# A change to a kernel

A Trainium2 kernel in raw Bass. Each change is traced through the code before it is run; then its result is given, and at the end why.

## The inputs

From the reference program:

~~~python
D_MODEL = 1024
BATCH = 1
SEQ = 1024
DEPTH = 1
DEC_BATCH = 8
DEC_SEQ = 16
PAST_LEN = 128
CHUNK = 64
EPS = 1e-6
NEG_INF = -1e30
GDN_HEADS = 4
GDN_DK = 128
GDN_DV = 128
GDN_CONV = 4
GDN_QK = GDN_HEADS * GDN_DK
GDN_V = GDN_HEADS * GDN_DV
GDN_CONV_CH = 2 * GDN_QK + GDN_V
SWA_HEADS = 4
SWA_KV_HEADS = 2
SWA_GROUP = SWA_HEADS // SWA_KV_HEADS
SWA_HD = 64
WINDOW = 128
WIN_CHUNKS = WINDOW // CHUNK
SWA_Q = SWA_HEADS * SWA_HD
SWA_KV = SWA_KV_HEADS * SWA_HD
SC_WIDTH = 256
SC_CONV = 3
MEM_TOKENS = 256
MEM_HEADS = 4
MEM_HD = D_MODEL // MEM_HEADS
D_FF = 2816
FFN_CONV = 3
IN_SIZES = (GDN_CONV_CH, GDN_V, GDN_HEADS, GDN_HEADS, SWA_Q, SWA_KV, SWA_KV, SC_WIDTH, SC_WIDTH, SC_WIDTH)
D_IN = GDN_CONV_CH + GDN_V + 2 * GDN_HEADS + SWA_Q + 2 * SWA_KV + 3 * SC_WIDTH
MIX_WIDTH = GDN_V + SWA_Q + SC_WIDTH
kernel_name = "hymba_gdn_swa_shortconv_streaming_step"
~~~

The reference program's inputs, by name, type and shape:

~~~text
x_prompt: float32 [1, 1024, 1024]
x_sample: float32 [8, 16, 1024]
mem_prompt: float32 [1, 256, 1024]
state_gdn: float32 [1, 8, 4, 128, 128]
state_gdn_conv: float32 [1, 8, 3, 1536]
cache_swa_k: float32 [1, 8, 128, 2, 64]
cache_swa_v: float32 [1, 8, 128, 2, 64]
state_sc_conv: float32 [1, 8, 2, 256]
cache_mem_k: float32 [1, 8, 256, 4, 256]
cache_mem_v: float32 [1, 8, 256, 4, 256]
state_ffn_conv: float32 [1, 8, 2, 5632]
norm_mix_g: float32 [1, 1024]
w_in: float32 [1, 1024, 3336]
w_gdn_conv: float32 [1, 4, 1536]
gdn_a_log: float32 [1, 4]
gdn_dt_bias: float32 [1, 4]
gdn_norm_g: float32 [1, 128]
swa_q_norm_g: float32 [1, 64]
swa_k_norm_g: float32 [1, 64]
swa_sinks: float32 [1, 4]
w_sc_conv: float32 [1, 3, 256]
w_o: float32 [1, 1024, 1024]
norm_mem_g: float32 [1, 1024]
mem_in_norm_g: float32 [1, 1024]
w_mq: float32 [1, 1024, 1024]
w_mk: float32 [1, 1024, 1024]
w_mv: float32 [1, 1024, 1024]
mem_q_norm_g: float32 [1, 256]
mem_k_norm_g: float32 [1, 256]
w_mo: float32 [1, 1024, 1024]
norm_ffn_g: float32 [1, 1024]
w_up: float32 [1, 1024, 5632]
w_ffn_conv: float32 [1, 3, 5632]
w_down: float32 [1, 2816, 1024]
~~~

## The kernel

This version passes the check below. Parts that the changes do not touch are left out, as marked.

~~~python
from contextlib import ExitStack
import concourse.bass as bass
from concourse import mybir
F32 = mybir.dt.float32
F32R = mybir.dt.float32r
ALU = mybir.AluOpType
ACT = mybir.ActivationFunctionType
AX = mybir.AxisListType
P = 128
D = 1024
KD = D // P
TP = 1024
NB, TB = 8, 16
TS = NB * TB
T = TP + TS
NT = T // P
PT = TP // P
NP = 3
TC = T // NP
PP = TP - 2 * TC
# ... lines 21 to 26 left out
FF = 2816
NF = FF // P
MEM = 256
SWA_HD = 64
V_MIX, V_MEM, V_MIN, V_FFN, V_MQ, V_GN, V_SQ, V_SK, V_GC, V_SC, V_FC = 0, 8, 16, 24, 32, 34, 35, 36, 37, 85, 91
# ... lines 32 to 34 left out
def xp_sample(buf, w, lo, n):
    s = TB + w - 1
    a = TP + w - 1
    return buf[:, a:a + NB * s].rearrange("p (b s) -> p b s", s=s)[:, :, lo:lo + n]
def seqs(ap):
    return ap.rearrange("p (b s) -> p b s", s=TB)
# ... lines 41 to 53 left out
    def sem(self, name):
        return self.stack.enter_context(self.nc.semaphore(name))
# ... lines 56 to 62 left out
    def sem(self, name):
        s = super().sem(name)
        self.sems.append(s)
        return s
# ... lines 67 to 83 left out
def setup(nc, C, A, ffn_old, ahead):
    with C.phase() as ph:
# ... lines 86 to 90 left out
        ffn_banks = ph.psum("ffn_old_t", [P, 2, 22, 16])
        loaded, ffn_landed, ready, turned, ffn_turned, copied = (ph.sem(f"s0_{n}") for n in (
# ... lines 93 to 127 left out
        def _(pool):
            step = stepper(pool, pool_step)
# ... lines 130 to 151 left out
def stepper(pool, sem):
    steps = 0
    def step(ins):
# ... lines 155 to 163 left out
    step(nc.gpsimd.affine_select(out=v, in_=one, compare_op=ALU.is_ge, fill=0.0, base=0,
                                 pattern=[[-s, P // s], [0, s]], channel_multiplier=1))
    step(nc.gpsimd.affine_select(out=v, in_=v, compare_op=ALU.is_ge, fill=0.0, base=s - 1,
                                 pattern=[[s, P // s], [0, s]], channel_multiplier=-1))
def masks(nc, C, blocks, pool, sem):
    step = stepper(pool, sem)
# ... lines 170 to 174 left out
        step(nc.gpsimd.affine_select(out=C.upto[:, kind, :], in_=blocks[:, k, :], compare_op=ALU.is_ge,
                                     fill=0.0, base=0, pattern=[[1, P]], channel_multiplier=-1))
        step(nc.gpsimd.affine_select(out=C.after[:, kind, :], in_=blocks[:, k, :], compare_op=ALU.is_gt,
                                     fill=0.0, base=0, pattern=[[-1, P]], channel_multiplier=1))
    for c in range(2):
        at = slice(64 * c, 64 * c + 64)
# ... lines 181 to 188 left out
def norm_turn(nc, C, tag, src, n_tiles, gain_col, out, out_lo=None, landed=(), ahead=None, with_masks=False,
              sums=None, split_first=None, room=None):
    with C.phase() as ph:
        group = 3 if n_tiles % 3 == 0 else n_tiles
        ng = n_tiles // group
        W = group * P
# ... lines 195 to 204 left out
        banks = ph.psum(f"{tag}_banks", [P, 4, 512])
        blocks = room[:, 7 * D:7 * D + 7 * P].rearrange("p (k c) -> p k c", k=7) if with_masks else None
        summed, rooted, inverted, scaled, turned, high, low = (
# ... lines 208 to 220 left out
        def _(act):
# ... lines 222 to 234 left out
            def turned_out(g):
                for k in range(KD):
                    i = g * KD + k
                    act.wait_ge(turned, i + 1)
                    nc.scalar.activation(out[:, k, g * W:g * W + W], banks[:, i % 4, 0:W], ACT.Copy,
                                         scale=C.vec[:, gain_col + k:gain_col + k + 1]).then_inc(high, 1)
# ... lines 241 to 246 left out
        def _(dve):
            def scale(g):
# ... lines 249 to 279 left out
class NormParts:
    GROUP, RING = 3, 4
    def __init__(self, nc, C, ph, tag, src, sums, gain_col, hi, lo, xn, banks):
        self.nc, self.C, self.src, self.sums, self.gain_col = nc, C, src, sums, gain_col
        self.hi, self.lo, self.banks = hi, lo, banks
        self.xn = xn.rearrange("p (i t d) -> p i t d", i=2, t=self.GROUP)
        self.root, self.inv = (ph.sb(f"{tag}_{n}", [P, NT]) for n in ("root", "inv"))
        self.rooted, self.inverted, self.scaled, self.turned, self.high, self.low = (
            ph.sem(f"{tag}_{n}") for n in ("rooted", "inverted", "scaled", "turned", "high", "low"))
# ... lines 289 to 295 left out
    def scale(self, dve, g):
# ... lines 297 to 315 left out
        k, cols, bank, gain = self.part(i)
# ... lines 317 to 319 left out
        k, cols, bank, gain = self.part(i)
# ... lines 321 to 343 left out
class FeatureWeights:
# ... lines 345 to 347 left out
        self.hi, self.lo = (C.sb(f"{tag}_w_{n}", [P, 2, KD, P], F32R, side="right") for n in ("hi", "lo"))
        self.landed = [C.sem(f"{tag}_w_landed{r}") for r in range(self.RING)]
        self.high, self.split = C.sem(f"{tag}_w_high"), C.sem(f"{tag}_w_split")
        self.dram = w_dram.rearrange("(k p) c -> p k c", p=P)
        self.columns = columns
    def load(self, sp, n):
        at = 0
# ... lines 355 to 390 left out
    tiles += [("conv", HEADS * j + h, [(512 * j + P * h, P)]) for j in (1, 0, 2) for h in range(HEADS)]
# ... lines 392 to 398 left out
GROUPS = ((PT, NT), (0, 4), (4, PT))
# ... lines 400 to 408 left out
class Blocks:
    def __init__(self, room):
# ... lines 411 to 414 left out
        self.xp = part(0, 2 * xp_len(4)).rearrange("p (a b) -> p a b", a=2)
        at = 2 * xp_len(4)
# ... lines 417 to 419 left out
        self.tail = part(at + 320, 54).rearrange("p (a b) -> p a b", a=2)
# ... lines 421 to 431 left out
def in_projection(nc, C, A, O, M, hi, lo, weights, spill, scratch):
# ... lines 433 to 435 left out
    at = {(kind, i): n for n, (kind, i, _) in enumerate(tiles)}
# ... lines 437 to 440 left out
    convs = [(n, i) for n, (kind, i, _) in enumerate(tiles) if kind == "conv"]
# ... lines 442 to 444 left out
    with C.phase() as ph:
        w_hi, w_lo, high, split = weights.hi, weights.lo, weights.high, weights.split
        R = M["blocks"]
        xp, y, old, tail, new_s, new_p = R.xp, R.y, R.old, R.tail, R.new_s, R.new_p
# ... lines 449 to 456 left out
        g, beta, up, tail_up, bu, gc = (M[n] for n in ("g", "beta", "up", "tail", "beta_up", "gc"))
        banks = ph.psum("proj_banks", [P, NP, 512])
# ... lines 459 to 526 left out
        def _(pe):
# ... lines 528 to 534 left out
            def turn_state(m):
                W = 3 if m < 2 else 4
# ... lines 537 to 589 left out
                    if n >= 1 and tiles[n - 1][0] == "conv":
                        turn_state(padded_of["conv", tiles[n - 1][1]])
# ... lines 592 to 622 left out
        def _(act):
# ... lines 624 to 673 left out
            def copy_v(e):
                act.wait_ge(v_turned, e + 1)
                for h in range(HEADS):
                    ins = nc.scalar.activation(kv[:, 4 + h, cols_of(e)], v_bank[:, h, :], ACT.Copy,
                                               scale=beta[:, tile_of(e), h:h + 1])
# ... lines 679 to 726 left out
                if n >= 1 and tiles[n - 1][0] == "conv":
# ... lines 728 to 733 left out
        def _(pool):
            def store_state(m):
                W = 3 if m < 2 else 4
# ... lines 737 to 751 left out
            for pad in range(14):
                W = 3 if pad < 2 else 4
# ... lines 754 to 784 left out
        def _(dve):
# ... lines 786 to 792 left out
            def taps(W, pad, vec0, stride):
                nonlocal steps
                L = xp_len(W) - (W - 1)
# ... lines 796 to 808 left out
            def gather_tail(m):
                W = 3 if m < 2 else 4
# ... lines 811 to 815 left out
            def save_state(m):
                W = 3 if m < 2 else 4
# ... lines 818 to 875 left out
            def eliminate(a, b):
                L, Y = square_of(R.tri), square_of(R.sol)
                for j in range(a, b):
# ... lines 879 to 881 left out
                    now = Y[:, 0:done, j + 1:B32]
                    stepped(nc.vector.tensor_tensor(now, now, part, ALU.subtract))
            def eliminate_sample():
                H = TB
                two_l, two_y = (buf.rearrange("p (b x) -> p b x", x=528)[:, :, 0:512].rearrange("p b (c r) -> p b c r", r=B32)
                                for buf in (R.tri, R.sol))
                for j in range(H - 1):
# ... lines 889 to 893 left out
                    now = two_y[:, :, 0:done, j + 1:H]
# ... lines 895 to 973 left out
def delta_scan(nc, C, A, O, M, spill, gc_by_head, ahead):
    q, kv, beta, tail, bu, dec = M["q"], M["kv"], M["beta"], M["tail"], M["beta_up"], M["gc_pairs"]
    R = M["blocks"]
    S_TILE = PT
    N = 2 * PT
    with C.phase() as ph:
        up = ph.sb("decay_up", [P, 3, HEADS, P])
# ... lines 981 to 988 left out
        S, Sg, u = (ph.sb(n, [P, HEADS, P]) for n in ("state", "state_decayed", "u"))
# ... lines 990 to 995 left out
        banks = [ph.psum(f"gdn_bank_{n}", [P, HEADS, P]) for n in range(8)]
# ... lines 997 to 1049 left out
        def _(pe):
# ... lines 1051 to 1115 left out
            def sample_o():
                for c in range(2):
                    now, other = rows_of(c)
# ... lines 1119 to 1139 left out
            def state_update(e, c):
                n = 2 * (e - 1) + c
                now, _ = rows_of(c)
# ... lines 1143 to 1149 left out
            def outputs(e, c):
                now, other = rows_of(c)
# ... lines 1152 to 1318 left out
        def _(pool):
            def masked(g):
                lo, hi = GROUPS[g]
# ... lines 1322 to 1334 left out
            def one_wq(b):
                slot = one[:, b % 2].rearrange("p h (a c) -> p h a c", a=2)
                c, now = b // 4, slice(TB * (b % 4), TB * (b % 4) + TB)
# ... lines 1338 to 1388 left out
        def _(dve):
# ... lines 1390 to 1417 left out
            def sample_u(c):
                now, _ = rows_of(c)
# ... lines 1420 to 1430 left out
            def new_u(e, c):
                n = 2 * (e - 1) + c
                now, _ = rows_of(c)
# ... lines 1434 to 1487 left out
def attention(nc, C, tag, scale, hide, sinks, scores, sample_scores, values, dest, loads=None, buffers=None,
# ... lines 1489 to 1491 left out
    with C.phase() as ph:
# ... lines 1493 to 1638 left out
        def _(act):
# ... lines 1640 to 1648 left out
            def exponentials(t):
# ... lines 1650 to 1655 left out
                for h in range(HEADS):
                    nc.scalar.activation(p[:, i, h, :], src[:, i, h, :], ACT.Exp, bias=nm[:, i, h:h + 1],
                                         scale=factor[:, t, h:h + 1] if factor is not None else 1.0 if hide else scale,
# ... lines 1659 to 1694 left out
        for to, name in ((self.k, "cache_swa_k"), (self.v, "cache_swa_v")):
            sp.dma_start(to[:], self.A[name][0].rearrange("b k h d -> k b (h d)")).then_inc(self.landed, 16)
PAIRS, PAIR_RING, RAW_RING = 2 * KD, 5, 4
# ... lines 1698 to 1702 left out
def window_and_memory(nc, C, A, O, M, ahead):
    sq, sk, sv = M["swa_q"], M["swa_k"], M["swa_v"]
    mem, mem_v, kT, kT_scratch = M["mem"], M["mem_v"], M["mem_k_t"], M["mem_k_scratch"]
    scale = float(SWA_HD) ** -0.5
    tile_at = [NT - 1] + list(range(NT - 1))
    last = NT - 1
    with C.phase() as ph:
# ... lines 1710 to 1722 left out
        w_hi, w_lo = (ph.sb(f"mkv_w_{n}", [P, PAIR_RING, 2, 512], F32R) for n in ("hi", "lo"))
        a_hi, a_lo = (ph.sb(f"mkv_act_{n}", [P, KD, MEM], F32R) for n in ("hi", "lo"))
# ... lines 1725 to 1757 left out
        def _(sp):
# ... lines 1759 to 1770 left out
            for j, (k, v) in enumerate((("p_swa_k", "p_swa_v"), ("s_swa_k", "s_swa_v"))):
                for name, at in ((k, k_rows[:, j, :]), (v, v_rows[:, PT - 1 + j, :])):
                    sp.dma_start(O[name][0].rearrange("b t h d -> (b t) (h d)"), at).then_inc(stored, 16)
# ... lines 1774 to 1786 left out
        def _(pe):
# ... lines 1788 to 1869 left out
            def output(i):
                t = tile_at[i]
                now = pT[:, i % 2]
# ... lines 1873 to 1928 left out
        def _(dve):
# ... lines 1930 to 1936 left out
            def low(f):
# ... lines 1938 to 1940 left out
                nc.vector.scalar_tensor_tensor(a_lo[:, f, :], bank[:, MEM * j:MEM * j + MEM], C.vec[:, V_MIN + f:V_MIN + f + 1],
                                               a_hi[:, f, :].bitcast(F32), ALU.mult, ALU.subtract).then_inc(m_low, 1)
            def weights_low(j):
                dve.wait_ge(w_high, j + 1)
                nc.vector.tensor_tensor(w_lo[:, j % PAIR_RING], raw[:, j % RAW_RING], w_hi[:, j % PAIR_RING].bitcast(F32),
                                        ALU.subtract).then_inc(split_dve, 1)
            def maxima(i):
# ... lines 1948 to 1961 left out
                nc.vector.tensor_tensor(es[:, b], C.sinks[:], mx[:, b], ALU.subtract).then_inc(max_step, 1)
                nc.vector.tensor_scalar(nm[:, b], mx[:, b], -1.0, None, ALU.mult).then_inc(max_step, 1)
            def denominators(i):
                b = i % 2
                dve.wait_ge(exp_done, EXPS * (i + 1))
                nc.vector.tensor_tensor(den[:, b], den[:, b], es[:, b], ALU.add).then_inc(den_step, 1)
# ... lines 1968 to 1975 left out
            def normalize_keys():
                dve.wait_ge(k_rooted, 1)
                nc.vector.tensor_scalar(k_mean[:], k_sums[:], 1.0 / 256, EPS, ALU.mult, ALU.add).then_inc(k_refined, 1)
# ... lines 1979 to 1982 left out
                nc.vector.scalar_tensor_tensor(k_inv[:], k_step[:], 1.5, k_inv[:], ALU.add, ALU.mult).then_inc(k_refined, 1)
# ... lines 1984 to 1988 left out
            def copy_keys(n):
                dve.wait_ge(k_turned, n + 1)
                nc.vector.tensor_tensor(kT[:, 2 * n:2 * n + 2, :], work[:, (2 + n) % 4].rearrange("p (a b) -> p a b", a=2),
                                        over(C.vec[:, V_MQ:V_MQ + 2], MEM), ALU.mult).then_inc(k_copied, 1)
# ... lines 1993 to 2033 left out
        def _(act):
            def root(r):
                act.wait_ge(summed, r + 1)
                nc.scalar.activation(logs[:, r, :].rearrange("p (n c) -> p n c", n=NP), row_bank(r)[:, :, 0:TC], ACT.Ln,
                                     scale=1.0 / SWA_HD, bias=C.eps[:, 0:1]).then_inc(logged, 1)
                act.wait_ge(logged, r + 1)
                nc.scalar.activation(logs[:, r, :], logs[:, r, :], ACT.Exp, scale=-0.5).then_inc(rooted, 1)
            def high(f):
# ... lines 2042 to 2046 left out
            def weights_high(j):
# ... lines 2048 to 2051 left out
                nc.scalar.activation(w_hi[:, j % PAIR_RING], raw[:, j % RAW_RING], ACT.Copy).then_inc(w_high, 1)
            def rows_out(g):
                m, c, t = g // 4, (g // 2) % 2, g % 2
                act.wait_ge(multiplied, KD * (g + 1))
                nc.scalar.activation(outs[m][:, t, 512 * c:512 * c + 512], m_flat, ACT.Copy).then_inc(m_copied, 1)
# ... lines 2057 to 2063 left out
            def copy_turned(i):
# ... lines 2065 to 2067 left out
                nc.scalar.activation(pT[:, i % 2], t_bank, ACT.Copy).then_inc(turned_copied, 1)
            def key_lengths():
# ... lines 2070 to 2077 left out
                nc.scalar.activation(k_logs[:], k_sums[:], ACT.Ln, scale=1.0 / 256, bias=C.eps[:, 0:1]).then_inc(k_logged, 1)
                act.wait_ge(k_logged, 1)
                nc.scalar.activation(k_inv[:], k_logs[:], ACT.Exp, scale=-0.5).then_inc(k_rooted, 1)
            nc.scalar.preload_act_table_set("natural_log_exp_and_others")
            act.wait_ge(v_turned, 1)
            nc.scalar.activation(v_rows[:, 0:8, :], t_bank, ACT.Copy).then_inc(v_copied, 1)
# ... lines 2084 to 2090 left out
            nc.scalar.activation(m_logs[:], m_sums[:], ACT.Ln, scale=1.0 / D, bias=C.eps[:, 0:1]).then_inc(m_logged, 1)
            act.wait_ge(m_logged, 1)
            nc.scalar.activation(m_inv[:], m_logs[:], ACT.Exp, scale=-0.5).then_inc(m_rooted, 1)
# ... lines 2094 to 2114 left out
        def _(pool):
            def weights_low(j):
                pool.wait_ge(w_high, j + 1)
                nc.gpsimd.tensor_tensor(w_lo[:, j % PAIR_RING], raw[:, j % RAW_RING], w_hi[:, j % PAIR_RING].bitcast(F32),
                                        ALU.subtract).then_inc(split_pool, 1)
# ... lines 2120 to 2140 left out
class RowWeights:
    RING = 3
    def __init__(self, C, tag, matrices, side="left"):
# ... lines 2144 to 2146 left out
    def at(self, i):
        return self.raw[:, i % self.RING, :]
    def load(self, sp, i):
        sp.dma_start(self.at(i), self.slices[i]).then_inc(self.landed[i % self.RING], 16)
# ... lines 2151 to 2159 left out
def row_projection(nc, C, tag, actT, n_tiles, weights, out, sums, residual=None, loaded=False, squares=None, stored=None,
                   stored_too=None):
    A_RING, together = 4, 3
    with C.phase() as ph:
        w_hi, w_lo = ph.sb(f"{tag}_w_hi", [P, KD, D], F32R), ph.sb(f"{tag}_w_lo", [P, KD, D], F32R)
        a_hi, a_lo = (ph.sb(f"{tag}_act_{n}", [P, A_RING, KD, P], F32R) for n in ("hi", "lo"))
        banks = ph.psum(f"{tag}_banks", [P, 8, 512])
# ... lines 2167 to 2186 left out
        def _(pe):
            def products(n, k):
                t, half = divmod(n, 2)
                col = slice(512 * half, 512 * half + 512)
# ... lines 2191 to 2210 left out
        def _(act):
            def act_hi_part(t):
                if t >= A_RING:
                    act.wait_ge(projected, 2 * (t - A_RING + 1))
                nc.scalar.activation(a_hi[:, t % A_RING], act_tile(t), ACT.Copy).then_inc(act_high, 1)
            act_hi_part(0)
            for k in range(KD):
                weights.wait(act, k)
                nc.scalar.activation(w_hi[:, k], weights.at(k), ACT.Copy).then_inc(w_high, 1)
# ... lines 2220 to 2245 left out
        def _(dve):
# ... lines 2247 to 2250 left out
            for n in range(2 * n_tiles):
# ... lines 2252 to 2256 left out
                nc.vector.tensor_tensor(to, to, banks[:, n % 8, :], ALU.add).then_inc(freed, 1)
def query_projection(nc, C, tag, src, src_sums, gain_col, hi, lo, weights, n_tiles, out, inv_norm, beside):
    RING = weights.RING
    with C.phase() as ph:
        w_hi, w_lo, high, split = weights.hi, weights.lo, weights.high, weights.split
        banks = ph.psum(f"{tag}_banks", [P, 2 * NP, 512])
        squares = ph.sb(f"{tag}_squares", [P, 2, T])
# ... lines 2264 to 2266 left out
        norm = NormParts(nc, C, ph, f"{tag}_norm", src, src_sums, gain_col, hi, lo,
                         out[:].rearrange("p k t -> p (k t)")[:, KD * T - 6 * D:KD * T],
# ... lines 2269 to 2283 left out
        def _(pe):
# ... lines 2285 to 2291 left out
            for n in range(n_tiles):
# ... lines 2293 to 2295 left out
                for p in range(NP):
                    for k in range(KD):
                        if n == 0:
                            norm.before_product(pe, p, k)
                        for i, (w, x) in enumerate(((w_hi, hi), (w_hi, lo), (w_lo, hi))):
                            ins = nc.tensor.matmul(banks[:, (n % 2) * NP + p, 0:TC], w[:, n % 2, k, :],
                                                   x[:, k, TC * p:TC * p + TC], start=(k == 0 and i == 0),
# ... lines 2303 to 2308 left out
        def _(act):
            def weights_high(n):
# ... lines 2311 to 2313 left out
                nc.scalar.activation(w_hi[:, n % 2], weights.raw[:, n % RING], ACT.Copy).then_inc(high, 1)
# ... lines 2315 to 2317 left out
            for n in range(n_tiles):
                for p in range(NP):
                    act.wait_ge(projected, NP * n + p + 1)
                    ins = nc.scalar.activation(out[:, n, TC * p:TC * p + TC], banks[:, (n % 2) * NP + p, 0:TC], ACT.Copy)
# ... lines 2322 to 2325 left out
            nc.scalar.activation(root[:], sums[:], ACT.Sqrt, scale=1.0 / 256, bias=C.eps[:, 0:1]).then_inc(rooted, 1)
# ... lines 2327 to 2337 left out
def memory_attention(nc, C, A, qT, inv_norm, kT, v, attnT):
# ... lines 2339 to 2378 left out
    def masks(pool, B, s, first, pT):
        for n in range(first, first + NB):
            slot, b = B["masked"][:, n % 2], n % NB
            if n >= 2:
# ... lines 2383 to 2388 left out
                nc.gpsimd.memset(slot[:, :, TB * was:TB * was + TB], 0.0)
            frm = qT[:, :, TP + TB * b:TP + TB * b + TB] if pT is None else pT[:, :, TB * b:TB * b + TB]
            nc.gpsimd.tensor_copy(slot[:, :, TB * b:TB * b + TB], frm).then_inc(B["masked_ready"], 1)
# ... lines 2392 to 2413 left out
    def sample_copies(dve, B, s, o_bank):
        for m in range(HEADS * NB):
# ... lines 2416 to 2418 left out
            nc.vector.tensor_tensor(B["kbT"][:, m % 2], o_bank[:, 4 * (m % 2):4 * (m % 2) + 4, :].rearrange(
                "p (j k) c -> p j (k c)", j=2), over(C.vec[:, V_MQ:V_MQ + 2], MEM), ALU.mult).then_inc(B["k_copied"], 1)
# ... lines 2421 to 2446 left out
class FfnWeights:
    def __init__(self, C, A):
        self.raw = C.sb("up_raw", [P, 2, KD, P])
        self.d_raw = C.sb("down_raw", [P, D])
        self.hi, self.lo = (C.sb(f"up_{n}", [P, 2, KD, P], F32R) for n in ("hi", "lo"))
        self.high, self.split = ([C.sem(f"f_{n}_{s}") for s in "gv"] for n in ("w_high", "split"))
# ... lines 2453 to 2455 left out
        self.d_landed = C.sem("f_d_landed")
    def load_up(self, sp, s, f):
        sp.dma_start(self.raw[:, s], self.w_up[:, :, bass.ds(P * f + FF * s, P)]).then_inc(self.w_landed[s], 16)
    def load_down(self, sp, f):
        sp.dma_start(self.d_raw[:], self.w_down[bass.ds(P * f, P), :]).then_inc(self.d_landed, 16)
    def high_first(self, nc, act, s):
        act.wait_ge(self.w_landed[s], 16)
        nc.scalar.activation(self.hi[:, s], self.raw[:, s], ACT.Copy).then_inc(self.high[s], 1)
    def low_first(self, nc, pool):
        for s in range(2):
            pool.wait_ge(self.high[s], 1)
            nc.gpsimd.tensor_tensor(self.lo[:, s], self.raw[:, s], self.hi[:, s].bitcast(F32), ALU.subtract
                                    ).then_inc(self.split[s], 1)
    def load_first(self, sp):
        self.load_up(sp, 0, 0)
        self.load_up(sp, 1, 0)
        self.load_down(sp, 0)
def ffn(nc, C, A, O, h, hi, lo, weights):
    W = 3
    L = xp_len(W)
    LY = L - (W - 1)
    NG = 2 * NT
    with C.phase() as ph:
        raw, d_raw, w_landed, d_landed = weights.raw, weights.d_raw, weights.w_landed, weights.d_landed
        w_hi, w_lo, w_high, split = weights.hi, weights.lo, weights.high, weights.split
        d_hi, d_lo = ph.sb("down_hi", [P, D], F32R), ph.sb("down_lo", [P, D], F32R)
        xp = ph.sb("ffn_conv_in", [P, 2, L])
        room = ph.sb("ffn_room", [P, 6 * D])
# ... lines 2484 to 2489 stand in the diff
        norm = NormParts(nc, C, ph, "nf", h, C.h_sums, V_FFN, hi, lo, room[:],
                         [banks[:, n, :] for n in (3, 4, 5, 7)])
        d_bank = (2, 6, 7, 0, 1)
        up, evacuated, padded, tailed, tap0, conv = (
            [ph.sem(f"f_{n}_{s}") for s in "gv"] for n in (
                "up", "evacuated", "padded", "tailed", "tap0", "conv"))
        d_split, d_high, silued, gated, a_high, a_ready, down, added, conv_step, zeroed = (
# ... lines 2497 to 2502 stand in the diff
            (xp[0:18, s], 2) for s in (G, V)]
        slot_of = [(b, j) for b, (_, n) in enumerate(row_slots) for j in range(n)][:2 * NF // 4]
        block = ph.block()
        def cycles(engine, body):
            body(0, True, 0, True)
            body(1, True, 1, True)
            with engine.Fori(2, NF - 1) as f:
                body(f, True, 2, True)
            body(NF - 1, True, 2, False)
            body(NF, False, 2, False)
        @block.sync
        def _(sp):
            weights.load_first(sp)
            sp.dma_start(old[:], C.ffn_old).then_inc(old_landed, 16)
            def body(f, now, before, more):
                if now and before:
                    for s in (G, V):
                        sp.wait_ge(split[s], f)
                        weights.load_up(sp, s, f)
                    sp.wait_ge(d_split, f)
                    weights.load_down(sp, f)
            cycles(sp, body)
            def store_y(t):
                sp.wait_ge(added, LAST + 2 * t + 2)
                to = O["y_prompt"][0, P * t:P * t + P, :] if t < PT else O["y_sample"].rearrange("b t d -> (b t) d")
                sp.dma_start(to, h[:, t, :]).then_inc(C.y_stored, 16)
            def store_rows(b):
                buf = row_slots[b][0]
                ms = [m for m, (at, _) in enumerate(slot_of) if at == b]
                c0, cn = 512 * ms[0], 512 * len(ms)
                sp.wait_ge(copied, ms[-1] + 1)
                sp.dma_start(O["p_ffn_conv"][0, 0][:, c0:c0 + cn], buf[0:2, 0:cn]).then_inc(C.ffn_rows_stored[0], 16)
                sp.dma_start(O["s_ffn_conv"][0].rearrange("b i c -> (b i) c")[:, c0:c0 + cn], buf[2:18, 0:cn]
# ... lines 2536 to 2544 left out
        def _(pe):
            def project(s, f, before):
                pe.wait_ge(split[s], f + 1)
                if before and s == V:
                    pe.wait_ge(evacuated[V], f)
                if s == G and before >= 2:
                    pe.wait_ge(added, NG * (f - 1) - 2)
                for p in range(NP):
                    n = 0
                    for k in range(KD):
                        if s == G and not before:
                            norm.before_product(pe, p, k)
                        for wt, x in ((w_hi, hi), (w_hi, lo), (w_lo, hi)):
                            ins = nc.tensor.matmul(banks[:, NP * s + p, 0:TC], wt[:, s, k, :], x[:, k, TC * p:TC * p + TC],
                                                   start=(n == 0), stop=(n == 3 * KD - 1))
                            n += 1
                    ins.then_inc(up[s], 1)
            def turn_rows(m):
                if m >= 3:
                    pe.wait_ge(copied, m - 2)
                for j in range(4):
                    s, i = divmod(4 * m + j, NF)
                    ins = nc.tensor.transpose(banks[0:18, NP + m % 3, P * j:P * j + P], tails[:, s, i, :], C.ident[:])
                ins.then_inc(turned, 1)
            def body(f, now, before, more):
                if now:
                    project(G, f, before)
                    project(V, f, before)
                else:
                    for s in (G, V):
                        pe.wait_ge(tailed[s], NF)
                    for m in range(3):
# ... lines 2577 to 2593 stand in the diff
            norm.first_third(pe)
            cycles(pe, body)
        @block.scalar
        def _(act):
            def weights_high(s, f, before):
                act.wait_ge(w_landed[s], 16 * (f + 1))
                if before:
                    act.wait_ge(up[s], NP * f)
                nc.scalar.activation(w_hi[:, s], raw[:, s], ACT.Copy).then_inc(w_high[s], 1)
            def evacuate(s, f, before):
                if before:
                    act.wait_ge(conv[s], f)
                    act.wait_ge(tailed[s], f)
                for p in range(NP):
                    act.wait_ge(up[s], NP * f + p + 1)
                    cn = TC if p < 2 else PP
                    nc.scalar.activation(xp[:, s, W - 1 + TC * p:W - 1 + TC * p + cn], banks[:, NP * s + p, 0:cn], ACT.Copy)
                nc.scalar.activation(xp_sample(xp[:, s, :], W, W - 1, TB), seqs(banks[:, NP * s + 2, PP:TC]), ACT.Copy
                                     ).then_inc(evacuated[s], 1)
            def first_tap(s, f, before):
                act.wait_ge(evacuated[s], f + 1)
                act.wait_ge(padded[s], f + 1)
                if before:
                    act.wait_ge(gated, f)
# ... lines 2618 to 2624 stand in the diff
                    weights_high(V, f, before)
                if before:
                    act.wait_ge(conv[G], f)
                    nc.scalar.activation(y[:, G, 0:LY], y[:, G, 0:LY], ACT.Silu).then_inc(silued, 1)
                    act.wait_ge(d_landed, 16 * f)
                    if before >= 2:
                        act.wait_ge(down, NG * (f - 1))
                    nc.scalar.activation(d_hi[:], d_raw[:], ACT.Copy).then_inc(d_high, 1)
                    act.wait_ge(gated, f)
                    nc.scalar.activation(a_hi[:], a[:], ACT.Copy).then_inc(a_high, 1)
                if now:
                    evacuate(G, f, before)
# ... lines 2637 to 2650 stand in the diff
                                     ).then_inc(copied, 1)
        @block.gpsimd
        def _(pool):
            weights.low_first(nc, pool)
            nc.gpsimd.memset(xp[:, :, 0:W - 1], 0.0).then_inc(zeroed, 1)
            pool.wait_ge(zeroed, 1)
            pool.wait_ge(old_landed, 16)
            def weights_low(s, f, before):
                pool.wait_ge(w_high[s], f + 1)
                nc.gpsimd.tensor_tensor(w_lo[:, s], raw[:, s], w_hi[:, s].bitcast(F32), ALU.subtract).then_inc(split[s], 1)
            def pads(s, f, before):
                if before:
                    pool.wait_ge(conv[s], f)
                nc.gpsimd.tensor_copy(xp_sample(xp[:, s, :], W, 0, W - 1),
                                      old[:, bass.ds(f + NF * s, 1), :].rearrange("p f (b i) -> p (f b) i", b=NB)).then_inc(padded[s], 1)
            def tail(s, f):
                pool.wait_ge(evacuated[s], f + 1)
                tile = bass.ds(f, 1)
# ... lines 2669 to 2675 stand in the diff
                    pool.wait_ge(d_high, f)
                    nc.gpsimd.tensor_tensor(d_lo[:], d_raw[:], d_hi[:].bitcast(F32), ALU.subtract).then_inc(d_split, 1)
                if now:
                    pads(G, f, before)
# ... lines 2680 to 2687 stand in the diff
            def taps(s, f):
                dve.wait_ge(tap0[s], f + 1)
                for j in (1, 2):
                    col = bass.ds(f + (V_FC + 2 * NF * j + NF * s), 1)
                    ins = nc.vector.scalar_tensor_tensor(y[:, s, 0:LY], xp[:, s, j:j + LY], C.vec[:, col],
                                                         y[:, s, 0:LY], ALU.mult, ALU.add)
                    if j == 1:
                        ins.then_inc(conv_step, 1)
# ... lines 2696 to 2702 stand in the diff
                    if before >= 2:
                        dve.wait_ge(a_ready, f - 1)
                        dve.wait_ge(a_high, f - 1)
                    nc.vector.tensor_tensor(a[:, 0:TP], y[:, G, 0:TP], y[:, V, 0:TP], ALU.mult)
                    nc.vector.tensor_tensor(seqs(a[:, TP:T]), xp_sample(y[:, G, :], W, 0, TB), xp_sample(y[:, V, :], W, 0, TB),
                                            ALU.mult).then_inc(gated, 1)
                    dve.wait_ge(a_high, f)
                    nc.vector.tensor_tensor(a_lo[:], a[:], a_hi[:].bitcast(F32), ALU.subtract).then_inc(a_ready, 1)
                if now:
                    taps(G, f)
                if before:
                    for n in range(NG):
                        t, half = divmod(n, 2)
                        to = h[:, t, 512 * half:512 * half + 512]
                        dve.wait_ge(down, NG * (f - 1) + n + 1)
                        if before >= 2:
                            dve.wait_ge(added, NG * (f - 2) + n + 1)
                        nc.vector.tensor_tensor(to, to, banks[:, d_bank[n % 5], :], ALU.add).then_inc(added, 1)
            norm.on_vector(dve)
            cycles(dve, body)
def program(nc, A, O):
    with ExitStack() as stack:
        C = Ctx(nc, stack)
        C.ident, C.ones, C.pair_ones = (C.sb(n, [P, P]) for n in ("ident", "ones", "pair_ones"))
        C.vec, C.k_gain = C.sb("vec", [P, V_ALL]), C.sb("k_gain", [P, 256])
        C.seq_mask = C.sb("seq_mask", [P, NB])
        C.h_sums = C.sb("h_sums", [P, NT])
        C.a_log, C.dt_bias, C.sinks, C.eps = (C.sb(n, [P, 4]) for n in ("a_log", "dt_bias", "sinks", "eps"))
        C.state_stored, C.window_stored, C.memory_stored, C.y_stored = (
            C.sem(f"{n}_stored") for n in ("state", "window", "memory", "y"))
        C.conv_stored, C.ffn_rows_stored = ([C.sem(f"{n}_stored{i}") for i in range(2)] for n in ("conv", "ffn_rows"))
        C.sc_landed, C.keys_stored = C.sem("sc_landed"), C.sem("keys_stored")
        C.spilled, C.spill_landed = [C.sem(f"spilled{i}") for i in range(2)], C.sem("spill_landed")
        x_tiles = [A["x_prompt"][0, P * t:P * t + P, :] for t in range(PT)] + [
            A["x_sample"].rearrange("b t d -> (b t) d")]
        C.ffn_old = nc.dram_tensor("ffn_old_kept", (P, 2 * NF, 16), F32, kind="Internal").ap()
        C.ffn_old_stored = C.sem("ffn_old_stored")
        columns = [cols for _, _, cols in column_tiles()]
        spill = nc.dram_tensor("spill", (len(SPILL), P, T), F32, kind="Internal").ap()
        gc_scratch = (nc.dram_tensor("gc_by_head", (HEADS, T), F32, kind="Internal").ap(),
                      nc.dram_tensor("gc_by_chunk", (2, NT * HEADS, 64), F32, kind="Internal").ap())
        mix = ExitStack()
        with ExitStack() as first:
            M = {}
            mix_phase = mix.enter_context(C.phase())
            C.mixT = mix_phase.sb("mixT", [P, KD, T], side="right")
            M["q"], M["gate"] = C.mixT[:, 0:4], C.mixT[0:8, 7]
            M["gc_pairs"] = C.mixT[:, 6:8].rearrange("p a b -> p (a b)").rearrange("p (t h c) -> p t h c", t=NT, h=HEADS)
            for name, shape in (("upto", [P, 2, P]), ("after", [P, 2, P]), ("block_mask", [P, P]), ("upto_pairs", [P, 2, 64]),
                                ("hide", [P, 3, 256])):
                M[name] = first.enter_context(nc.sbuf_tensor(name, shape, F32))
# ... lines 2754 to 2756 left out
            M["ffn_old"] = keys_values.enter_context(nc.sbuf_tensor("ffn_old", [P, 2 * NF, 16], F32))
            M["kv"] = keys_values.enter_context(nc.sbuf_tensor("kv", [P, 8, T], F32))
            delta = keys_values.enter_context(ExitStack())
            for name in ("g", "beta", "up", "tail", "beta_up", "gc"):
                M[name] = delta.enter_context(nc.sbuf_tensor(f"gate_{name}", [P, NT, HEADS], F32))
            M["blocks"] = Blocks(delta.enter_context(nc.sbuf_tensor("room", [P, ROOM], F32)))
            x_rows = M["kv"][:].rearrange("p a b -> p (a b)").rearrange("p (t d) -> p t d", d=D)
            with C.phase() as ph:
# ... lines 2765 to 2772 left out
                xn_hi, xn_lo = (ph.sb(f"x_{n}", [P, KD, T], F32R) for n in ("hi", "lo"))
                norm_turn(nc, C, "nx", x_rows, NT, V_MIX, xn_hi, xn_lo, landed=x_landed, with_masks=True,
                          room=C.mixT[:].rearrange("p k t -> p (k t)"),
# ... lines 2776 to 2783 left out
            M["mem_k_scratch"] = nc.dram_tensor("mem_k_t_kept", (P, KD, MEM), F32, kind="Internal").ap()
            swa = first.enter_context(nc.sbuf_tensor("swa_rows", [P, 4, T], F32, side="right"))[:]
# ... lines 2786 to 2802 left out
        with ExitStack() as second:
            kT = second.enter_context(nc.sbuf_tensor("mem_k_t", [P, KD, MEM], F32))
            v = second.enter_context(nc.sbuf_tensor("mem_v", [P, 2, D], F32))
            with C.phase() as ph:
                hn_hi, hn_lo = (ph.sb(f"hn_{n}", [P, KD, T], F32R, side="right") for n in ("hi", "lo"))
# ... lines 2808 to 2813 left out
                qT = second.enter_context(nc.sbuf_tensor("mem_q_t", [P, KD, T], F32))
                inv_norm = second.enter_context(nc.sbuf_tensor("mem_q_inv_norm", [P, NT, HEADS], F32))
                query_projection(nc, C, "mq", h, C.h_sums, V_MEM, hn_hi, hn_lo, weights, KD, qT, inv_norm, load_memory)
            attnT = attn.enter_context(nc.sbuf_tensor("mem_attn_t", [P, KD, T], F32, side="right"))
# ... lines 2818 to 2821 left out
        hi, lo = (C.sb(f"h_{n}", [P, KD, T], F32R) for n in ("hi", "lo"))
        weights = FfnWeights(C, A)
        ffn(nc, C, A, O, h, hi, lo, weights)
# ... lines 2825 to 2851 left out
~~~

## The check

Each version is built for the chip and then run in the instruction-level simulator with its race detector on. The run must end, and the outputs must be finite and agree with the reference within bounds. A version can fail by a data race, a semaphore race, a deadlock, NaN or inf, wrong values, a read of memory that it has not written, or a refusal by the build. The simulator fills memory that was never written with NaN and refuses most reads of bytes that still belong to an earlier tile.

## Change 1, to the kernel above

~~~diff
--- before.py
+++ after.py
@@ -2484,6 +2484,9 @@
         y = room[:, 0:2 * (LY + 2)].rearrange("p (s c) -> p s c", s=2)
         a = ph.sb("ffn_gated", [P, T])
         a_hi, a_lo = ph.sb("gated_hi", [P, T], F32R), ph.sb("gated_lo", [P, T], F32R)
+        end_d_hi, end_d_lo = (w[:, 0].rearrange("p k c -> p (k c)") for w in (w_hi, w_lo))
+        end_hi, end_lo = hi[:, 0], lo[:, 0]
+        end_taps = room[:, 2 * (LY + 2):2 * (LY + 2) + 2 * LY].rearrange("p (j c) -> p j c", j=2)
         old, old_landed = ph.sb("ffn_old_back", [P, 2 * NF, 16]), ph.sem("f_old_landed")
         tails = ph.sb("ffn_tails", [P, 2, NF, 18])
         banks = ph.psum("ffn_banks", [P, 8, 512])
@@ -2497,6 +2500,10 @@
             ph.sem(f"f_{n}") for n in ("d_split", "d_high", "silued", "gated", "a_high", "a_ready", "down",
                                        "added", "conv_step", "zeroed"))
         turned, copied = ph.sem("f_turned"), ph.sem("f_copied")
+        end_evacuated, end_tapped, end_step, end_gated, end_high, end_ready = (ph.sem(f"f_end_{n}") for n in (
+            "evacuated", "tapped", "step", "gated", "high", "ready"))
+        def end_cols(p):
+            return slice(p * TC, p * TC + TC if p < 2 else LY)
         G, V = 0, 1
         LAST = NG * (NF - 1)
         row_slots = [(raw[0:18].rearrange("p s k c -> p (s k c)"), 4)] + [(y[0:18, s], 2) for s in (G, V)] + [
@@ -2577,17 +2584,21 @@
                         turn_rows(m)
                 if before:
                     pe.wait_ge(evacuated[G], f + 1 if now else NF)
-                    pe.wait_ge(a_ready, f)
+                    if now:
+                        pe.wait_ge(a_ready, f)
                     pe.wait_ge(d_split, f)
+                    x_hi, x_lo, m_hi, m_lo = (a_hi, a_lo, d_hi, d_lo) if now else (end_hi, end_lo, end_d_hi, end_d_lo)
                     for n in range(NG):
                         t, half = divmod(n, 2)
                         bank = banks[:, d_bank[n % 5], :]
+                        if not now and n % 6 == 0:
+                            pe.wait_ge(end_ready, n // 6 + 1)
                         if n >= 5 or before >= 2:
                             pe.wait_ge(added, NG * (f - 1) + n - 4)
                         tok, col = slice(P * t, P * t + P), slice(512 * half, 512 * half + 512)
-                        nc.tensor.matmul(bank, a_hi[:, tok], d_hi[:, col], start=True, stop=False)
-                        nc.tensor.matmul(bank, a_hi[:, tok], d_lo[:, col], start=False, stop=False)
-                        nc.tensor.matmul(bank, a_lo[:, tok], d_hi[:, col], start=False, stop=True
+                        nc.tensor.matmul(bank, x_hi[:, tok], m_hi[:, col], start=True, stop=False)
+                        nc.tensor.matmul(bank, x_hi[:, tok], m_lo[:, col], start=False, stop=False)
+                        nc.tensor.matmul(bank, x_lo[:, tok], m_hi[:, col], start=False, stop=True
                                          ).then_inc(down, 1)
                         if not now and n % 2 and n < NG - 1:
                             turn_rows(3 + n // 2)
@@ -2618,7 +2629,42 @@
                 col = bass.ds(f + (V_FC + NF * s), 1)
                 nc.scalar.activation(y[:, s, 0:LY], xp[:, s, 0:LY], ACT.Copy, scale=C.vec[:, col]
                                      ).then_inc(tap0[s], 1)
+            def last_tile():
+                f = NF - 1
+                act.wait_ge(d_landed, 16 * NF)
+                act.wait_ge(up[G], NP * NF)
+                nc.scalar.activation(end_d_hi[:], d_raw[:], ACT.Copy).then_inc(d_high, 1)
+                act.wait_ge(conv[G], NF)
+                nc.scalar.activation(y[:, G, 0:LY], y[:, G, 0:LY], ACT.Silu).then_inc(silued, 1)
+                act.wait_ge(conv[V], f)
+                act.wait_ge(tailed[V], f)
+                act.wait_ge(padded[V], NF)
+                act.wait_ge(gated, f)
+                for p in range(NP):
+                    act.wait_ge(up[V], NP * f + p + 1)
+                    cn = TC if p < 2 else PP
+                    ins = nc.scalar.activation(xp[:, V, W - 1 + TC * p:W - 1 + TC * p + cn], banks[:, NP * V + p, 0:cn], ACT.Copy)
+                    if p == 2:
+                        ins.then_inc(end_evacuated, 1)
+                        ins = nc.scalar.activation(xp_sample(xp[:, V, :], W, W - 1, TB), seqs(banks[:, NP * V + 2, PP:TC]), ACT.Copy)
+                        ins.then_inc(evacuated[V], 1)
+                        act.wait_ge(evacuated[V], NF)
+                    else:
+                        ins.then_inc(end_evacuated, 1)
+                    act.wait_ge(end_evacuated, p + 1)
+                    at = end_cols(p)
+                    for j in range(W):
+                        to = y[:, V, at] if j == 0 else end_taps[:, j - 1, at]
+                        col = V_FC + 2 * NF * j + NF * V + f
+                        ins = nc.scalar.activation(to, xp[:, V, at.start + j:at.stop + j], ACT.Copy, scale=C.vec[:, col:col + 1])
+                    ins.then_inc(end_tapped, 1)
+                for p in range(NP):
+                    act.wait_ge(end_gated, p + 1)
+                    at = slice(p * TC, p * TC + TC)
+                    nc.scalar.activation(end_hi[:, at], a[:, at], ACT.Copy).then_inc(end_high, 1)
             def body(f, now, before, more):
+                if not now:
+                    return
                 if before:
                     first_tap(V, f - 1, before >= 2)
                 if now and before:
@@ -2637,14 +2683,16 @@
                     first_tap(G, f, before)
                     if more:
                         weights_high(G, f + 1, True)
-                    evacuate(V, f, before)
+                        evacuate(V, f, before)
+                    else:
+                        last_tile()
             norm.factors()
             weights.high_first(nc, act, 0)
             norm.on_scalar(act, lambda: weights.high_first(nc, act, 1))
             cycles(act, body)
             for s in (G, V):
                 act.wait_ge(split[s], NF)
-                act.wait_ge(conv[s], NF)
+            act.wait_ge(end_ready, NP)
             for m, (b, j) in enumerate(slot_of):
                 act.wait_ge(turned, m + 1)
                 nc.scalar.activation(row_slots[b][0][:, 512 * j:512 * j + 512], banks[0:18, NP + m % 3, :], ACT.Copy
@@ -2669,7 +2717,34 @@
                 nc.gpsimd.tensor_copy(tails[:, s, tile, 0:2], xp[:, s, TP:TP + 2].unsqueeze(1))
                 nc.gpsimd.tensor_copy(tails[:, s, tile, 2:18].rearrange("p f (b i) -> p (f b) i", b=NB),
                                       xp_sample(xp[:, s, :], W, TB, 2)).then_inc(tailed[s], 1)
+            def last_tile():
+                f = NF - 1
+                pool.wait_ge(d_high, NF)
+                nc.gpsimd.tensor_tensor(end_d_lo[:], d_raw[:], end_d_hi[:].bitcast(F32), ALU.subtract).then_inc(d_split, 1)
+                pads(V, f, True)
+                pool.wait_ge(silued, NF)
+                pool.wait_ge(a_ready, f)
+                for p in range(NP):
+                    at = end_cols(p)
+                    pool.wait_ge(end_tapped, p + 1)
+                    if p == 2:
+                        tail(V, f)
+                    for j in range(W - 1):
+                        nc.gpsimd.tensor_tensor(y[:, V, at], y[:, V, at], end_taps[:, j, at], ALU.add).then_inc(end_step, 1)
+                        pool.wait_ge(end_step, (W - 1) * p + j + 1)
+                    now = slice(p * TC, p * TC + (TC if p < 2 else PP))
+                    ins = nc.gpsimd.tensor_tensor(a[:, now], y[:, G, now], y[:, V, now], ALU.mult)
+                    if p == 2:
+                        ins = nc.gpsimd.tensor_tensor(seqs(a[:, TP:T]), xp_sample(y[:, G, :], W, 0, TB),
+                                                      xp_sample(y[:, V, :], W, 0, TB), ALU.mult)
+                    ins.then_inc(end_gated, 1)
+                for p in range(NP):
+                    at = slice(p * TC, p * TC + TC)
+                    pool.wait_ge(end_high, p + 1)
+                    nc.gpsimd.tensor_tensor(end_lo[:, at], a[:, at], end_hi[:, at].bitcast(F32), ALU.subtract).then_inc(end_ready, 1)
             def body(f, now, before, more):
+                if not now:
+                    return
                 if now and before:
                     weights_low(V, f, before)
                 if before:
@@ -2680,8 +2755,10 @@
                     tail(G, f)
                     if more:
                         weights_low(G, f + 1, True)
-                    pads(V, f, before)
-                    tail(V, f)
+                        pads(V, f, before)
+                        tail(V, f)
+                    else:
+                        last_tile()
             cycles(pool, body)
         @block.vector
         def _(dve):
@@ -2696,7 +2773,7 @@
                         dve.wait_ge(conv_step, 2 * f + s + 1)
                 ins.then_inc(conv[s], 1)
             def body(f, now, before, more):
-                if before:
+                if before and now:
                     taps(V, f - 1)
                     dve.wait_ge(conv[V], f)
                     dve.wait_ge(silued, f)
~~~

### Trace

1. The diff, in order:
 - Setup views: `end_d_hi/lo` = slot 0 of `w_hi/w_lo` as [P,1024]; `end_hi/lo` = `hi[:,0]`, `lo[:,0]` as [P,T]; `end_taps` = two LY-wide rows of `room` behind `y`.
 - Six semaphores `f_end_*`; `end_cols(p)`.
 - PE: `a_ready` is awaited only if `now`; the last down product reads the end views and waits `end_ready` at n = 0, 6, 12.
 - ACT: `last_tile` in body 21; body 22 returns at once; the final waits on `conv[s]` become `end_ready >= 3`.
 - Pool: `last_tile` does d_lo, pads, tap sums, gating and low parts; body 22 returns.
 - DVE: body 22 skips taps, gating and a_lo, and keeps the adds.

2. Sizes. NF=22, NG=18, TC=384, PP=256. `L = xp_len(3)`, whose definition is left out. The sample layout implies 1026+8*18=1170, so LY=1168. `end_taps` spans columns 2340 to 4676 of 6144, inside `room`. `end_cols` gives 0:384, 384:768, 768:1168. All Pool operands are SBUF, so the PSUM ban is not touched.

3. Does `end_d_hi` overwrite weights in use? ACT waits `up[G] >= 66`, which is the third group of `project(G, 21)`, so PE has read `w_hi[:,0]` and `w_lo[:,0]`. Pool writes `end_d_lo` after `d_high >= 22`, hence after that. `d_high` is 21 after body 21's own part and 22 in `last_tile`. `d_landed` 16*22 comes from SP body 21 after `d_split >= 21`. This closes.

4. Does `end_hi` overwrite activations in use? ACT passes `up[V] >= 64, 65, 66` before its end loop, and 66 is the last projection matmul of all. `end_lo` follows `end_high`. This closes too.

5. The xp[V] path. Before writing, ACT waits `conv[V] >= 21`, `tailed[V] >= 21`, `padded[V] >= 22`. Pool's pads come after `d_high` 22, which ACT has already issued, so there is no cycle. p=0 writes columns 2:386 and taps read up to 386; p=1 writes to 770 and reads to 770; p=2 writes 770:1026 plus the samples and reads to 1170 after `evacuated[V] >= NF`. Columns 0:2 come from the `zeroed` memset. The vector column 91+44j+22+21 matches the `taps` formula.

6. y and a. ACT overwrites `y[:,V]` after `gated >= 21`, when DVE's product of tile 20 has read it. Pool overwrites `a` after `a_ready >= 21`; DVE's a_lo of tile 20 itself followed `a_high >= 21`, so both readers are done. Pool's in-place sums wait `end_step` 1 to 6. The prompt gating 768:1024 and sample gating from column 1026 cover `a` up to 1152. `silued >= 22` guards `y[:,G]`. These close.

7. Row staging. ACT copies rows after `end_ready >= 3`, so Pool has finished with both y halves. PE's turns 0 to 2 write banks 3, 4, 5 after `tailed[V] >= 22`, which followed `evacuated[V] >= 22`. Turn 3 waits `copied >= 1`, which needs `end_ready` 3; Pool reaches that without any down product. No deadlock appears here.

8. The removed wait `a_ready >= f` in body 22. What else did it order? DVE runs body 21 as: `taps(V, 20)`, gating, a_lo (`a_ready` 21), `taps(G, 21)`, then the 18 adds of tile 20, raising `added` from 360 to 378. In the old code `a_ready` 22 came from body 22, so it also proved that all 378 adds were done.

9. Down banks across the tile edge. `d_bank = (2, 6, 7, 0, 1)`, indexed n % 5. Tile 20: n=15 uses bank 2 and is freed by add 360+16 = 376; n=16 uses bank 6, add 377; n=17 uses bank 7, add 378; n=13 uses bank 0, add 374; n=14 uses bank 1, add 375.
 Tile 21 in body 22 waits `added >= NG * (f - 1) + n - 4`:
 - n=0, bank 2: waits 374, needs 376.
 - n=1, bank 6: waits 375, needs 377.
 - n=2, bank 7: waits 376, needs 378.
 - n=3, bank 0: waits 377, needs 374, enough.
 - n=5, bank 2: waits 379, exactly tile 21's first add.
 So the printed wait is right within a tile and short by two at the edge.

10. What covers the edge in ordinary bodies? `project(G)` waits `NG * (f - 1) - 2`, which covers bank 2, and `a_ready >= f` covers 6 and 7. Body 22 calls no `project`, and the change drops its `a_ready` wait. Do the other waits in body 22 cover it?
 - `tailed[V] >= 22`: Pool, after `end_tapped` 3. ACT and Pool have by then waited on DVE only for `conv[G]` 22, `conv[V]` 21, `gated` 21 and `a_ready` 21.
 - `conv[G]` 22 comes from `taps(G, f)`, which stands before the adds in DVE's body.
 - `evacuated[G] >= 22` and `d_split >= 22` come from ACT and Pool with no later DVE event.
 - `end_ready >= 1` chains to `end_high`, `end_gated`, `silued` 22 and `conv[G]` 22, again before the adds.
 None of them carries adds 375 to 378.

11. Consequence: PE may start `nc.tensor.matmul(bank, x_hi[:, tok], m_hi[:, col], start=True, stop=False)` on bank 2 at n=0 with `added` at 374, while DVE's add 376 still reads that bank. Banks 6 and 7 are exposed in the same way. The Trainium skill says a TensorE write and a VectorE access to one bank and quadrant at the same time is a collision with no hardware arbitration; besides that, the new product could replace the unread sum. PE's program order only orders PE's own matmuls, not the DVE reader.

12. Could timing hide it? The Pool and ACT chain in `last_tile` is long, so the adds may often be finished, and values may then be right. That is not an order: no semaphore path exists, and a detector that follows semaphores sees unordered accesses.

13. Remaining places: `conv_step` reaches 43 at `taps(G, 21)`, consistent with 2*21+1. `end_ready` counts 1, 2, 3 match token thirds 0:384, 384:768, 768:1152, i.e. n = 0, 6, 12. Each new semaphore is raised only by compute instructions of one engine, so no semaphore race is seen.

14. Weighing: the end views, counts and staging close. The one fault is the lost ordering between DVE's last tile-20 adds and PE's first tile-21 down products on banks 2, 6 and 7. It exists on every schedule as a missing edge, while wrong values would need unlucky timing. The forecast is a data race on PSUM.

Verdict before the run: it fails with a data race (chance of passing: 9 in 100).

### Result

The version failed with a data race.

~~~text
PsumBankConflict: PSUM bank conflict (core 0): DVE READ(ffn_banks) and the earlier PE WRITE(ffn_banks) both use PSUM bank 2, partitions 0-31, and nothing orders them: the earlier instruction is PE instruction #9719 and engine DVE is only synchronized with PE instructions through #9700.
Prior Instruction I-11668 :  PE Matmult wait:S[f_added]>=374 out=[dt.float32@ffn_banks_set+1024:[[4096, 128], [1, 512]]] in=[dt.float32r@up_hi_set:[[2048, 128], [1, 512]], dt.float32r@h_hi_set:[[9216, 128], [1, 128]]] start_tensor_calc=True stop_tensor_calc=False tile_size=(128, 128) tile_position=(0, 0) 
Current Instruction I-12576 : DVE TensorTensor wait:S[f_added]>=358 out=[dt.float32@h_set+7680:[[9216, 128], [1, 512]]] in=[dt.float32@h_set+7680:[[9216, 128], [1, 512]], dt.float32@ffn_banks_set+1024:[[4096, 128], [1, 512]]] op=AluOpType.add  update:S[f_added]++1
~~~

## Trying a fix

Steps 9 to 11 found it: the PE write waiting `f_added`>=374 is n=0 of tile 21 on bank 2, and the DVE read waiting 358 is tile 20's n=15 (h_set+7680), whose add makes 376. Body 22 must await all 378 adds, covering banks 2, 6 and 7.

~~~diff
--- before.py
+++ after.py
@@ -2587,4 +2587,6 @@
                     if now:
                         pe.wait_ge(a_ready, f)
+                    else:
+                        pe.wait_ge(added, NG * (f - 1))
                     pe.wait_ge(d_split, f)
                     x_hi, x_lo, m_hi, m_lo = (a_hi, a_lo, d_hi, d_lo) if now else (end_hi, end_lo, end_d_hi, end_d_lo)
~~~

In body 22 the new wait asks for `added` at 18*21 = 378, so every DVE read of tile 20's banks precedes tile 21's first product. DVE reaches 378 from PE's tile 20 products, already issued in body 21, and from other steps of body 21 such as `taps(G, 21)`; none of these needs PE's body 22, so no cycle arises. The other edges of `last_tile` recount as closed. What remains is a fault in the end path or in a left-out line that the collision hid, a small risk. Chance of passing: 87 in 100.

The patched version passed the check.

The run confirms that the added wait closes the collision and builds no deadlock; the patched version was not run on a chip. It cures the fault by ordering. It gives up a small overlap: "must await all 378 adds" holds for n=2, while n=0 needs 376 and n=1 needs 377. The printed code shows no other place to mend: bodies with `now` true keep `a_ready`.

## Why change 1 failed

The rule is that a product may overwrite a bank only after the add that read its last sum. `NG * (f - 1) + n - 4` states this for a ring of five within one tile. The ring restarts at each tile, 18 is not a multiple of 5, and so n=0, 1, 2 ask for two adds too few. Before the change, `a_ready >= f` protected them, because DVE issues a_lo after the previous body's adds.

A chip is exposed too (not run): the Trainium skill's PSUM page says a TensorE write overlapping a VectorE read in one bank and quadrant raises `PSUM_COLLISION`, with wrong data. The start=True product could also replace an unread sum. The hit depends on timing.

The trace in hindsight. Steps 8 to 11 decided it and hold. Step 2 rested on the left-out `xp_len`, taking L=1170 from the sample layout; step 12's remark that the chain may often hide the race was a guess. The pass supports the closings of steps 3 to 7 and 13 in the simulator, since the patched version keeps the end views, the staging and the `a_ready` wait under `if now:`. The exposure on banks 6 and 7, named in step 11, is not in the message, but the same arithmetic gives it, and the added wait covers both.

To carry over. When a wait is dropped because its data is no longer used, check which buffer reuse it also ordered. For a ring that restarts each tile with a count not divisible by its length, recount the release wait across the tile edge.
